# A change to a kernel

A Trainium2 kernel in raw Bass. Each change is traced through the code before it is run; then its result is given, and at the end why.

## The inputs

From the reference program:

~~~python
D_MODEL = 1024
BATCH = 1
SEQ = 256
DEPTH = 2
N_A = DEPTH // 2
N_B = DEPTH - N_A
CONV_WIDTH = 31
N_HEADS = 8
HEAD_DIM = 64
V_DIM = 2 * HEAD_DIM
QK_WIDTH = 2 * N_HEADS * HEAD_DIM
V_WIDTH = N_HEADS * V_DIM
N_BUCKETS = 32
MAX_DISTANCE = 128
Q_BLOCK = 128
N_EXPERTS = 16
N_GROUPS = 4
EXPERTS_PER_GROUP = N_EXPERTS // N_GROUPS
TOP_K = 2
D_EXPERT = 512
ALPHA = (2.0 * DEPTH) ** 0.25
BETA = (8.0 * DEPTH) ** -0.25
LN_EPS = 1e-5
DEPTH_2 = 1
N_META = 16
SSD_HEAD_DIM = 64
SSD_INNER = D_MODEL
SSD_HEADS = SSD_INNER // SSD_HEAD_DIM
SSD_GROUPS = 2
SSD_STATE = 128
SSD_CONV = 4
CHUNK = 128
SB_HEAD_DIM = 64
SB_WIDTH = D_MODEL
SB_HEADS = SB_WIDTH // SB_HEAD_DIM
MIX_WIDTH = SSD_INNER + SB_WIDTH
D_FF = 256 * ((8 * D_MODEL // 3 + 255) // 256)
FFN_CONV = 3
EPS = 1e-6
XBC_WIDTH = SSD_INNER + 2 * SSD_GROUPS * SSD_STATE
OFF_Z = 0
OFF_XBC = OFF_Z + SSD_INNER
OFF_DT = OFF_XBC + XBC_WIDTH
OFF_Q = OFF_DT + SSD_HEADS
OFF_K = OFF_Q + SB_WIDTH
OFF_V = OFF_K + SB_WIDTH
def setup_inputs(seed=0):
    out = dict(first_inputs(seed))
    for name, value in second_inputs(seed + 1).items():
        if name != "x":
            out[name + "_2"] = value
    return out
def setup_inputs(seed=0):
    import zlib
    import numpy as np
    out = dict(_drawn_inputs(seed))
    spreads = {}
    factors = {'b_subln_g': 2.852, 'ssd_conv_b_2': 6.832, 'ffn_conv_b_2': 8.0}
    for name, (base, spread) in spreads.items():
        noise = np.random.default_rng([zlib.crc32(name.encode()), seed]).standard_normal(out[name].shape)
        drawn = base * np.exp(spread * noise) if base else spread * noise
        out[name] = __import__('jax').numpy.asarray(drawn.astype(out[name].dtype))
    for name, factor in factors.items():
        out[name] = (out[name] * factor).astype(out[name].dtype)
    return out
~~~

## The kernel

This version passes the check below. Parts that the changes do not touch are left out, as marked.

~~~python
import math
from contextlib import ExitStack
import numpy as np
import concourse.bass as bass
from concourse import mybir
ARENA = 16640
F32 = mybir.dt.float32
ALU = mybir.AluOpType
ACT = mybir.ActivationFunctionType
AX_X = mybir.AxisListType.X
P = 128
D = 1024
KC = D // P
SEQ = 256
META = 16
L = META + SEQ
DEPTH = 2
ALPHA = (2.0 * DEPTH) ** 0.25
LN_EPS = 1e-5
TAPS = 31
HEADS, HD = 8, 64
N_BUCKETS, MAX_DISTANCE = 32, 128
LAMBDA_INIT = 0.8 - 0.6 * math.exp(-0.3 * 1)
MASKED = -1e30
EXPERTS, GROUPS, PER_GROUP, DE = 16, 4, 4, 512
RING = 6
BANKS = 4
# ... lines 28 to 46 left out
]
VEC_COL = {}
for _tile, _rows in enumerate(VEC_ROWS):
    _at = 0
    for _name, _first, _n in _rows:
        VEC_COL.setdefault(_name, _tile * P + _at)
        _at += _n
# ... lines 54 to 60 stand in the diff
    ("ffn_T", 6), ("up", 2 * FC),
]
def first_jobs():
    at, out = 0, {}
    for name, n in JOBS:
        out[name] = at
        at += n
# ... lines 68 to 84 left out
        self.eng, self.sem, self.n = eng, sem, 0
# ... lines 86 to 89 left out
def program(nc, a, out, stop=None):
    ctx = ExitStack()
    def sb(name, *shape):
        return ctx.enter_context(nc.sbuf_tensor(name, list(shape), F32))
    def sem(name):
        return ctx.enter_context(nc.semaphore(name))
    FJ = first_jobs()
    ring = sb("ring", P, RING, 4096)
    x_nat = sb("x_nat", P, 3, D)
    xT = sb("xT", P, KC, L)
# ... lines 100 to 106 left out
    eps_cols = sb("eps_cols", P, 2)
# ... lines 108 to 114 left out
    small = sb("small", P, 64)
    stats = sb("stats", P, 3, 2, 6)
    arena = sb("arena", P, ARENA)
    psum = ctx.enter_context(nc.psum_tensor("psum", [P, 8, 512], F32))
    rel_scratch = nc.dram_tensor("rel_scratch", (HEADS, 3 * P), F32).ap()
    slot_loaded = [sem(f"slot_loaded{i}") for i in range(RING)]
    job_done = sem("job_done")
    bank_free = [sem(f"bank_free{i}") for i in range(BANKS)]
# ... lines 123 to 128 left out
    var_ready, std_ready = sem("var_ready"), sem("std_ready")
    dve_step, act_step = Chain(nc.vector, sem("dve_step")), Chain(nc.scalar, sem("act_step"))
    pool_step = Chain(nc.gpsimd, sem("pool_step"))
    def carve(at, *shape):
        n = int(np.prod(shape))
        assert at + n <= ARENA, (at, n)
        flat = arena[:, at:at + n]
        if len(shape) == 1:
            return flat
        names = "abcd"[:len(shape)]
        return flat.rearrange(f"p ({' '.join(names)}) -> p {' '.join(names)}", **dict(zip(names, shape)))
# ... lines 140 to 142 left out
    def bank(j):
        return psum[:, j % BANKS, :]
    def take_bank(j):
        if j >= BANKS:
            nc.tensor.wait_ge(bank_free[j % BANKS], j // BANKS)
    def job_ready(eng, j):
        eng.wait_ge(job_done, j + 1)
# ... lines 150 to 152 left out
    def products(dst, pairs):
        for n, (lhsT, rhs) in enumerate(pairs):
            last = nc.tensor.matmul(dst, lhsT, rhs, start=(n == 0), stop=(n == len(pairs) - 1))
        return last
    def columns_of(w, at, n=512):
        return w[:, at:at + n].rearrange("(k p) n -> p k n", p=P)
    units = []
    def add_units(name, srcs, last_jobs):
        first = len(units)
        for s, j in zip(srcs, last_jobs):
            units.append((s, ("job", j)))
        unit_at[name] = first
    unit_at = {}
# ... lines 166 to 168 left out
    add_units("pw2", [columns_of(a["a_w_pw2"][0], c) for c in (0, 512)], [FJ["pw2"] + n for n in (1, 3)])
# ... lines 170 to 175 left out
    def add_moe(layer):
        unit_at[f"moe{layer}"] = len(units)
        for e in range(EXPERTS):
            first = group_first(layer, e // PER_GROUP)
            units.append((("gate", layer, e), ("job", first + IN_GROUP["G", e % PER_GROUP])))
            units.append((("up", layer, e), ("job", first + IN_GROUP["U", e % PER_GROUP])))
# ... lines 182 to 190 stand in the diff
    add_units("w_z", [columns_of(w_in, c) for c in (0, 512)], [FJ["z"] + n for n in (3, 7)])
    add_units("w_xbc", [columns_of(w_in, OFF_XBC + c) for c in (0, 512, 1024)], [FJ["xbc"] + n for n in (3, 7, 11)])
    unit_at["w_sb_q"], unit_at["w_sb_k"] = len(units), len(units) + 2
    for n in range(4):
        units.append((columns_of(w_in, (OFF_Q, OFF_K)[n // 2] + 512 * (n % 2)), ("qk", 4 * n + 4)))
    add_units("w_sb_v", [columns_of(w_in, OFF_V + c) for c in (0, 512)], [FJ["sb_v"] + n for n in (3, 7)])
    add_units("w_out", [columns_of(w_out[part * D:part * D + D], half * 512) for half in range(2) for part in range(2)],
              [FJ["w_out"] + n for n in (3, 3, 7, 7)])
    add_units("w_up", [(columns_of(w_up, 2 * P * n, 2 * P), columns_of(w_up, D_FF + 2 * P * n, 2 * P))
                       for n in range(FC // 2)], [FJ["up"] + 4 * n + 3 for n in range(FC // 2)])
    unit_at["w_down"] = len(units)
# ... lines 202 to 207 left out
    slots, before, landed = [], [], []
    for u in range(len(units)):
        if u < unit_at["w_sb_q"]:
            slots.append(u % RING)
        else:
            others = [s % RING for s in range(unit_at["w_sb_q"], unit_at["w_sb_q"] + RING)
                      if s % RING not in (q_slot, k_slot)]
            slots.append(others[(u - unit_at["w_sb_q"]) % len(others)])
        same = [v for v in range(u) if slots[v] == slots[u]]
        before.append(same[-1] if same else None)
        src = units[u][0]
        dmas = 2 if isinstance(src, tuple) and not isinstance(src[0], str) else 1
        landed.append((landed[same[-1]] if same else 0) + 16 * dmas)
    def slot(u):
        return ring[:, slots[u], :]
    def slot_k(u, n=512):
        return slot(u).rearrange("p (k n) -> p k n", n=n)
    def unit_ready(u):
# ... lines 226 to 231 stand in the diff
        def slot_freed(u, i=0):
            if before[u] is None:
                return
# ... lines 235 to 240 stand in the diff
                sp.wait_ge(down_ready, free[1])
            else:
                sp.wait_ge(down_done[free[1]], free[2] + PER_GROUP * i)
        def load(u, src, dst=None):
            sp.dma_start(slot_k(u) if dst is None else dst, src).then_inc(slot_loaded[slots[u]], 16)
        def load_expert(u, kind, layer, e):
            if kind == "down":
                src = a["moe_w_down"][layer, e if isinstance(e, int) else bass.ds(e, 1)]
                src = src.rearrange("(k p) n -> p k n" if isinstance(e, int) else "a (k p) n -> p (a k) n", p=P)
                load(u, src, slot_k(u, D))
# ... lines 251 to 254 left out
        sp.dma_start(x_nat[:, 1:3, :], a["x"][0].rearrange("(t p) n -> p t n", p=P)).then_inc(x_loaded, 16)
        sp.wait_ge(rows_sent, 1)
# ... lines 257 to 270 left out
        while u < until:
# ... lines 272 to 284 left out
            elif isinstance(src, tuple):
                for side in range(2):
                    sp.dma_start(slot_k(u)[:, :, side * 256:side * 256 + 256], src[side]).then_inc(
# ... lines 288 to 307 left out
    def transposes_pe(first, tiles, src, ready=None):
        j = first
        for t in tiles:
            n = TILE_N[t]
            if ready is not None:
                ready(t)
            for half in range(2):
                take_bank(j)
                for c in range(4):
                    at = (4 * half + c) * P
                    last = nc.tensor.transpose(bank(j)[:, c * P:c * P + n], src(t)[0:n, at:at + P], ident[0:n, 0:n])
                last.then_inc(job_done, 1)
                j += 1
    def transposes_out(first, tiles, dst, gain=None):
        act = nc.scalar
        j = first
        for t in tiles:
            n, at = TILE_N[t], TILE_AT[t]
            for half in range(2):
                job_ready(act, j)
                src = bank(j).rearrange("p (c t) -> p c t", c=4)[:, :, 0:n]
                if gain is None:
                    act.activation(dst[:, 4 * half:4 * half + 4, at:at + n], src, ACT.Copy).then_inc(
                        bank_free[j % BANKS], 1)
                else:
                    for c in range(4):
                        last = act.activation(dst[:, 4 * half + c, at:at + n], src[:, c, :], ACT.Copy,
                                              scale=column(gain, 4 * half + c))
                    last.then_inc(bank_free[j % BANKS], 1)
                j += 1
    def load_norm(k, gain, bias=None):
        act = nc.scalar
        norm_count[k % 2] += 32
        act.dma_start(norm_rows[:, k % 2, 0, :], gain.partition_broadcast(P)).then_inc(norm_loaded[k % 2], 16)
        b = gain if bias is None else bias
        act.dma_start(norm_rows[:, k % 2, 1, :], b.partition_broadcast(P)).then_inc(norm_loaded[k % 2], 16)
    rsqrt_n = [0]
# ... lines 345 to 353 stand in the diff
    def reciprocal_of(dve, values, n):
        dve.wait_ge(std_ready, n)
        dve_step(dve.reciprocal(values, values))
    def layer_norm(k, name, normed, last=False):
        mean_var = small[:, 2:6].rearrange("p (t s) -> p t s", s=2)
        root = next_sqrt()
        @block.vector
        def _(dve):
# ... lines 362 to 366 left out
            for t in (1, 2):
                dve_last = dve.bn_aggr(small[:, 2 * t:2 * t + 2], stats[:, t, :, :])
            dve_last.then_inc(var_ready, 1)
            reciprocal_of(dve, mean_var[:, :, 1], root)
            for t in (1, 2):
                dve_step(dve.tensor_scalar(x_nat[:, t, :], x_nat[:, t, :], small[:, 2 * t:2 * t + 1],
                                           small[:, 2 * t + 1:2 * t + 2], ALU.subtract, ALU.mult))
# ... lines 374 to 380 stand in the diff
        def _(pe):
            transposes_pe(FJ[name], (1, 2), lambda t: x_nat[:, t, :], lambda t: pe.wait_ge(normed, t))
        @block.scalar
        def _(act):
            transposes_out(FJ[name], (1, 2), xT)
    def project_natural(first, u0, lhs, tiles, k_chunks, bias=None):
        j = first
        for half in range(2):
            unit_ready(u0 + half)
            for t in tiles:
                n, at = TILE_N[t], TILE_AT[t]
                take_bank(j)
# ... lines 393 to 395 left out
                products(bank(j)[0:n, :], pairs).then_inc(job_done, 1)
                j += 1
    def project_turned(first, parts, turned, tiles=(0, 1, 2)):
        for half in range(2):
            chunks = range(4 * half, 4 * half + 4)
            for i, (*part_units, src, ready) in enumerate(parts):
# ... lines 402 to 404 left out
                for c in chunks:
# ... lines 406 to 412 left out
                    if i == len(parts) - 1:
                        last.then_inc(job_done, 1)
        j = first + KC
        for half in range(2):
            all_read_out(nc.tensor, first + 4 * half + 4)
            for t in tiles:
# ... lines 419 to 423 left out
                last.then_inc(job_done, 1)
                j += 1
    def turned_in(first, turned, function=ACT.Copy):
        for c in range(KC):
            job_ready(nc.scalar, first + c)
            nc.scalar.activation(turned[:, c, :], bank(first + c)[:, 0:L], function).then_inc(
                bank_free[(first + c) % BANKS], 1)
    def add_residual(first, tiles=(1, 2)):
# ... lines 432 to 442 left out
    lam_rows, subln_rows = carve(14628, 4, HD), carve(14884, 2 * HD)
# ... lines 444 to 451 left out
    def constants():
# ... lines 453 to 473 left out
        def _(act):
            act.wait_ge(rows_cleared, 1)
            for tile, parts in enumerate(VEC_ROWS):
                at = 0
                for name, first, n in parts:
                    src = a[name]
                    src = src.rearrange("a b (c p) -> (a b c) p" if len(src.shape) == 3 else "a (c p) -> (a c) p", p=P)
                    act.dma_start(rows[at:at + n, tile, :], src[first:first + n, :]).then_inc(consts_loaded, 16)
# ... lines 482 to 491 left out
            act.dma_start(x_nat[0:META, 0, :], a["meta_tokens_2"]).then_inc(inputs_loaded, 16)
            act.dma_start(lam_rows[:, :, :], a["b_lambda"][0].partition_broadcast(P)).then_inc(inputs_loaded, 16)
            act.dma_start(subln_rows, a["b_subln_g"][0].partition_broadcast(P)).then_inc(inputs_loaded, 16)
# ... lines 495 to 498 left out
            act.activation(vec[:, :], bank(FJ["vec"]), ACT.Copy).then_inc(bank_free[FJ["vec"] % BANKS], 1)
            transposes_out(FJ["conv_xT"], (1, 2), xT)
        @block.tensor
        def _(pe):
# ... lines 503 to 507 left out
            last.then_inc(job_done, 1)
# ... lines 509 to 513 left out
    squares = carve(4500, KC, SEQ)
    sig = carve(6600, 2, SEQ)
    mean_b, rstd_b = carve(7200, SEQ), carve(7500, SEQ)
# ... lines 517 to 523 left out
    def diagonal(eng, n):
# ... lines 525 to 531 left out
        eng.activation(diags[:, n % DIAGS, :], ident[:, :], ACT.Copy,
                       scale=column("a_w_dw", (n % TAPS) * KC + chunk)).then_inc(diag_made, 1)
# ... lines 534 to 536 left out
    def conformer():
        root = next_sqrt()
        @block.tensor
        def _(pe):
            for n in range(KC):
# ... lines 542 to 549 left out
                last.then_inc(job_done, 1)
            pe.wait_ge(inputs_loaded, INPUT_DMAS * 16)
            take_bank(FJ["iota"])
            products(bank(FJ["iota"])[:, 0:P], [(ones[:, :], upto[:, :])]).then_inc(job_done, 1)
            take_bank(FJ["relb"])
            products(bank(FJ["relb"])[0:HEADS, 0:3 * P], [(rel_w[:, :], buckets)]).then_inc(job_done, 1)
            for i, c in enumerate(PE_CHUNKS):
# ... lines 557 to 559 left out
                for tap in range(TAPS):
# ... lines 561 to 564 left out
                    last.then_inc(taps_used if tap < TAPS - 1 else job_done, 1)
# ... lines 566 to 569 left out
            products(bank(j)[:, 0:SEQ], [(ones[:, :], conv[:, c, :]) for c in range(KC)]).then_inc(job_done, 1)
# ... lines 571 to 573 left out
            products(bank(j)[:, 0:SEQ], [(ones[:, :], squares[:, c, :]) for c in range(KC)]).then_inc(job_done, 1)
            pe.wait_ge(act_ready, KC)
            j = FJ["pw2"]
            for half in range(2):
                unit_ready(unit_at["pw2"] + half)
                for t in (0, 1):
# ... lines 580 to 582 left out
                    products(bank(j), pairs).then_inc(job_done, 1)
                    j += 1
        @block.gpsimd
        def _(pool):
            c = POOL_CHUNK
            pool.wait_ge(glu_ready, c + 1)
            for tap in range(TAPS):
                src, w = glu[:, c, tap:tap + SEQ], column("a_w_dw", tap * KC + c)
                if tap == 0:
                    pool.tensor_scalar(conv[:, c, :], src, w, column("a_b_dw", c), ALU.mult, ALU.add).then_inc(
# ... lines 593 to 600 left out
                pool.tensor_tensor(conv[:, c, :], conv[:, c, :], term, ALU.add).then_inc(pool_tap, 1)
        @block.scalar
        def _(act):
            for n in range(DIAGS):
                diagonal(act, n)
            for n in range(KC):
# ... lines 607 to 610 left out
                act.activation(sig[:, n % 2, :], bank(j)[:, SEQ:2 * SEQ], ACT.Sigmoid,
                               bias=column("a_b_pw1", KC + n)).then_inc(sig_ready, 1)
            job_ready(act, FJ["iota"])
            act.activation(counting[:, :], bank(FJ["iota"])[:, 0:P], ACT.Copy).then_inc(
                bank_free[FJ["iota"] % BANKS], 1)
            job_ready(act, FJ["relb"])
            act.activation(by_distance[:, 0:SEQ], bank(FJ["relb"])[0:HEADS, 0:SEQ], ACT.Copy).then_inc(
# ... lines 618 to 620 left out
            def taps_out(i):
                j, c = FJ["conv"] + i, PE_CHUNKS[i]
                job_ready(act, j)
                act.activation(conv[:, c, :], bank(j)[:, 0:SEQ], ACT.Identity, bias=column("a_b_dw", c)).then_inc(
                    bank_free[j % BANKS], 1)
            for n in range(DIAGS, len(PE_CHUNKS) * TAPS):
                if n >= TAPS and n % TAPS == 12:
                    taps_out(n // TAPS - 1)
                diagonal(act, n)
            taps_out(len(PE_CHUNKS) - 1)
# ... lines 631 to 637 stand in the diff
                               scale=column("a_ln_g", c)).then_inc(act_ready, 1)
        @block.vector
        def _(dve):
            dve_step(dve.memset(glu[:, :, 0:PAD], 0.0))
            def gated(n):
                j = FJ["glu"] + n
                dve.wait_ge(sig_ready, n + 1)
                dve.scalar_tensor_tensor(glu[:, n, PAD:PAD + SEQ], bank(j)[:, 0:SEQ], column("a_b_pw1", n),
                                         sig[:, n % 2, :], ALU.add, ALU.mult).then_inc(glu_ready, 1)
# ... lines 647 to 680 left out
            dve.tensor_copy(rstd_b, bank(j)[:, 0:SEQ]).then_inc(var_ready, 1)
# ... lines 682 to 707 left out
    def route(layer):
# ... lines 709 to 717 left out
        def _(dve):
# ... lines 719 to 721 left out
            dve.tensor_tensor(sel, aff, router_b[:, :].unsqueeze(1).broadcast_to([P, 2, EXPERTS]),
                              ALU.add).then_inc(bank_free[J % BANKS], 1)
# ... lines 724 to 727 left out
            first = True
            for hi in range(PER_GROUP):
                for lo in range(hi):
                    dve.tensor_tensor(pair, sg[:, :, :, lo], sg[:, :, :, hi], ALU.add)
                    dve_step(dve.tensor_tensor(cmp, sg[:, :, :, lo], sg[:, :, :, hi], ALU.is_ge))
                    if first:
                        dve.tensor_copy(group_score, pair)
                        first = False
# ... lines 736 to 767 left out
        def _(pe):
# ... lines 769 to 773 left out
            last.then_inc(job_done, 1)
# ... lines 775 to 779 left out
            products(bank(J + 1)[:, 2 * GROUPS:3 * GROUPS],
                     [(ones[:, :], won[:, 0, :]), (ones[:, :], won[:, 1, :])]).then_inc(job_done, 1)
# ... lines 782 to 787 left out
    def overflow(layer):
# ... lines 789 to 797 left out
        def _(pe):
            def body():
                pe.nop().then_inc(w_free, 1)
                with pe.Fori(0, EXPERTS) as i:
# ... lines 802 to 809 left out
                    for n in range(2):
                        pe.wait_ge(w_loaded, i * 48 + 16 * (n + 1))
                        w = over_w.rearrange("p (k n) -> p k n", n=512)
                        products(psum[:, n, :], [(tokens[:, k, :], w[:, k, :]) for k in range(KC)]).then_inc(w_free, 1)
# ... lines 814 to 833 left out
        def _(act):
            def body():
                with act.Fori(0, EXPERTS) as i:
# ... lines 837 to 846 left out
                    act.activation(seatsT[:, 0, :], psum[:, 3, 0:2 * P], ACT.Copy).then_inc(tokens_out, 1)
                    load(1, "moe_w_up", DE)
                    act.activation(silu_g[:, 0, :], psum[:, 0, :], ACT.Silu).then_inc(silu_out, 1)
                    load(2, "moe_w_down", D)
                    act.wait_ge(turned, i + 1)
                    act.activation(hidT[:, 0, :], psum[:, 2, :], ACT.Copy).then_inc(hidT_out, 1)
                    act.wait_ge(w_free, i * 3 + 4)
                    act.activation(over_y.rearrange("p (b n) -> p b n", b=2), psum[:, 4:6, :], ACT.Copy).then_inc(
# ... lines 855 to 857 left out
        def _(dve):
            def body():
                dve.tensor_copy(over_slots.rearrange("p t (g e) -> p t g e", g=GROUPS),
                                slot_of.unsqueeze(3).broadcast_to([P, 2, GROUPS, PER_GROUP]))
                dve.tensor_scalar(over_hi, counting[:, :], float(P), None, ALU.add).then_inc(added, 1)
# ... lines 863 to 882 left out
    def experts(layer):
# ... lines 884 to 893 left out
        def done(eng, j, i=0):
            eng.wait_ge(job_done, j + 1 + i * GROUP_JOBS)
        def read_out(eng, j, i=0):
            eng.wait_ge(bank_free[j % BANKS], j // BANKS + 1 + i * (GROUP_JOBS // BANKS))
        def next_group_jobs(g):
            if g == 0:
                return B, B + 1, B + 2, B + 3
            first = group_first(layer, g - 1)
            return tuple(first + IN_GROUP[x] for x in (("X", 0), ("X", 1), ("R", 0), ("S", 0)))
        @block.vector
        def _(dve):
# ... lines 905 to 926 left out
            with dve.Fori(0, GROUPS - 1) as i:
                dve.wait_ge(job_done, group_first(layer, 0) + i * GROUP_JOBS)
# ... lines 929 to 936 left out
            for t in range(2):
                for half in range(2):
                    job_ready(dve, j)
                    dve.tensor_tensor(x_nat[:, t + 1, half * 512:half * 512 + 512],
                                      base[:, t, half * 512:half * 512 + 512], bank(j), ALU.add).then_inc(
# ... lines 942 to 944 left out
        def _(act):
# ... lines 946 to 949 left out
            def turned(j, e, i):
                done(act, j, i)
                act.activation(hidT[:, e % 2, :], bank(j), ACT.Copy).then_inc(bank_free[j % BANKS], 1)
            def gathered(jobs, g, i=0):
                for half in range(2):
                    j = jobs[half]
                    done(act, j, i)
                    act.activation(tokens[:, 4 * half:4 * half + 4, :], bank(j).rearrange("p (c s) -> p c s", c=4),
                                   ACT.Copy).then_inc(bank_free[j % BANKS], 1)
                j = jobs[3]
                done(act, j, i)
                dst = seatsT[:, g, :] if isinstance(g, int) else seatsT[:, bass.ds(g, 1), :]
                src = bank(j)[:, 0:2 * P] if isinstance(g, int) else bank(j)[:, 0:2 * P].unsqueeze(1)
                act.activation(dst, src, ACT.Copy).then_inc(bank_free[j % BANKS], 1)
            def summed(g):
                act.wait_ge(down_done[layer], g * PER_GROUP + PER_GROUP)
                dst = y_all[:, g, :] if isinstance(g, int) else y_all[:, bass.ds(g, 1), :]
                src = psum[:, SUM[0]:SUM[1] + 1, :].rearrange("p b n -> p (b n)")
                act.activation(dst, src if isinstance(g, int) else src.unsqueeze(1), ACT.Copy).then_inc(sum_free, 1)
# ... lines 969 to 986 left out
        def _(pe):
            def free(j, i=0):
# ... lines 989 to 991 left out
            def fetch(jobs, n, i=0):
                pe.wait_ge(seats_ready, n)
                for half in range(2):
                    free(jobs[half], i)
                    gather(half, bank(jobs[half])).then_inc(job_done, 1)
                free(jobs[2], i)
                products(bank(jobs[2])[:, 0:PER_GROUP], [(seats[:, t, :], gate_cell[:, t, :]) for t in range(2)]
                         ).then_inc(job_done, 1)
# ... lines 1000 to 1002 left out
                last.then_inc(job_done, 1)
            def up_gate(kind, e, i, g=0):
# ... lines 1005 to 1008 left out
                products(bank(j), [(tokens[:, k, :], slot_k(u)[:, k, :]) for k in range(KC)]).then_inc(job_done, 1)
            def turn(j, e, i, g=0):
# ... lines 1011 to 1014 left out
                last.then_inc(job_done, 1)
# ... lines 1016 to 1027 left out
            def group(i, g=0):
                first, second, _, _ = next_group_jobs(g)
# ... lines 1030 to 1052 left out
            for t in range(2):
                for half in range(2):
                    take_bank(j)
                    products(bank(j), [(seatsT[:, n, t * P:t * P + P], y_all[:, n, half * 512:half * 512 + 512])
                                       for n in range(GROUPS)]).then_inc(job_done, 1)
# ... lines 1058 to 1079 left out
    kT, qT = carve(0, KC, SEQ), carve(2048, KC, SEQ)
    v_nat = carve(4096, 2, D)
    bias = carve(6144, HEADS, SEQ)
    o_nat = carve(8192, 2, D)
    oT = carve(10240, KC, L)
    probs, mixed, mixedT = carve(12416, 2, 2, SEQ), carve(13440, 2, SEQ), carve(13952, 2, SEQ)
    neg_lam = small[:, 8:9]
    bias_loaded = sem("bias_loaded")
# ... lines 1088 to 1095 stand in the diff
            for kind, m in (("scores", n), ("turn", n - 1), ("values", n - 2)):
                if 0 <= m < PAIRS:
                    order[kind, m] = FJ["att_heads"] + len(order)
        return order
    AJ = att_jobs()
    @stage
    def attention():
# ... lines 1103 to 1126 stand in the diff
                    pe.matmul(bank(j)[:, comp * SEQ:comp * SEQ + keys], flip, bias[:, h, SEQ - keys:SEQ],
                              start=True, stop=False)
                    last = pe.matmul(bank(j)[:, comp * SEQ:comp * SEQ + keys], qT[rows, c, b * P:b * P + P],
# ... lines 1130 to 1136 stand in the diff
                for kb in range(b + 1):
# ... lines 1138 to 1144 stand in the diff
                products(bank(j)[:, 0:P], [(mixedT[:, n % 2, kb * P:kb * P + P], v_nat[:, kb, h * P:h * P + P])
                                           for kb in range(b + 1)]).then_inc(job_done, 1)
# ... lines 1147 to 1158 stand in the diff
        def _(act):
# ... lines 1160 to 1175 stand in the diff
                    act.wait_ge(mixed_ready, n - 1)
                for comp in range(2):
                    m = 16 + 4 * (n % 2) + comp
                    last = act.activation(probs[:, n % 2, comp, 0:keys], bank(j)[:, comp * SEQ:comp * SEQ + keys],
                                          ACT.Exp, bias=small[:, m:m + 1], accum_out=small[:, m + 2:m + 3])
                last.then_inc(probs_ready, 1)
# ... lines 1182 to 1188 stand in the diff
                    job_ready(act, AJ["values", n - 2])
# ... lines 1190 to 1203 stand in the diff
            pairs = lam_rows[:, :, :].rearrange("p (a b) d -> p a b d", b=2)
            dve_step(dve.tensor_tensor(lam_rows[:, 0:2, :], pairs[:, :, 0, :], pairs[:, :, 1, :], ALU.mult))
            dve.tensor_reduce(small[:, 10:12], lam_rows[:, 0:2, :], AX_X, ALU.add).then_inc(lam_summed, 1)
            for half in range(2):
                for t in range(2):
                    j = FJ["att_v"] + 2 * half + t
                    job_ready(dve, j)
                    dve.tensor_copy(v_nat[:, t, half * 512:half * 512 + 512], bank(j)).then_inc(
                        bank_free[j % BANKS], 1)
            dve.wait_ge(lam_exp, 1)
# ... lines 1214 to 1220 stand in the diff
                src = bank(j).rearrange("p (c k) -> p c k", c=2)[:, :, 0:keys]
# ... lines 1222 to 1228 stand in the diff
                dve_step(dve.tensor_scalar(small[:, m + 1:m + 2], small[:, m + 1:m + 2], neg_lam, None, ALU.mult))
                if n >= 2:
                    job_ready(dve, AJ["turn", n - 2])
                dve_step(dve.tensor_scalar(mixed[:, n % 2, 0:keys], probs[:, n % 2, 0, 0:keys], small[:, m:m + 1],
                                           None, ALU.mult))
                dve.scalar_tensor_tensor(mixed[:, n % 2, 0:keys], probs[:, n % 2, 1, 0:keys],
# ... lines 1235 to 1244 stand in the diff
                if n < PAIRS:
                    row_max(n)
                if 1 <= n <= PAIRS:
# ... lines 1248 to 1265 stand in the diff
    @stage
    def ffn_norm1():
        layer_norm(3, "ffn1_xT", normed[3], last=True)
    ALL = (0, 1, 2)
    def rms(name, tiles, src, dst, scaled, root):
        lo, hi = 48 + tiles[0], 48 + tiles[-1] + 1
        cleared, summed = sem(f"{name}_cleared"), sem(f"{name}_summed")
        @block.scalar
        def _(act):
            if name in ("ssd_norm", "ffn_post"):
                act.preload_act_table(ACT.Sqrt)
            act.wait_ge(cleared, 1)
            for t in tiles:
                n = TILE_N[t]
                act_last = act.activation(dst(t)[0:n], src(t)[0:n], ACT.Square,
                                          accum_out=small[0:n, 48 + t:49 + t])
            act_last.then_inc(summed, 1)
            act.wait_ge(summed, 1)
            act.activation(small[:, lo:hi], small[:, lo:hi], ACT.Sqrt, bias=eps_cols[:, 1:2],
                           scale=1.0 / D).then_inc(std_ready, 1)
        @block.vector
        def _(dve):
            dve.memset(small[:, lo:hi], 1.0).then_inc(cleared, 1)
# ... lines 1289 to 1293 left out
    def rms_to_T(name, job_name, src, dst, dstT, gain, pe_first=None, act_between=None):
# ... lines 1295 to 1299 left out
        block.tensor(lambda pe: transposes_pe(FJ[job_name], ALL, dst, lambda t: pe.wait_ge(scaled, t + 1)))
# ... lines 1301 to 1325 left out
    def qk_copy(n):
        nc.scalar.wait_ge(qk_done, n + 1)
        dst, scale = (sqT, 0.125) if n < KC else (skT, 1.0)
        nc.scalar.activation(dst[:, n % KC, :], psum[:, BANKS + n % 4, 0:L], ACT.Copy, scale=scale).then_inc(qk_out, 1)
# ... lines 1330 to 1334 left out
    def inner():
        @block.tensor
        def _(pe):
            project_turned(FJ["z"], [(unit_at["w_z"], unit_at["w_z"] + 1, xT, None)], zT)
            for c in range(XC):
# ... lines 1340 to 1342 left out
                products(bank(j)[:, 0:L], [(slot_k(u)[:, k, (c % 4) * P:(c % 4) * P + P], xT[:, k, :])
                                           for k in range(KC)]).then_inc(job_done, 1)
# ... lines 1345 to 1350 left out
            last.then_inc(job_done, 1)
# ... lines 1352 to 1354 left out
        def _(act):
            turned_in(FJ["z"], zT, ACT.Silu)
            j = FJ["z"] + KC
            for half in range(2):
                for t in ALL:
                    n = TILE_N[t]
                    job_ready(act, j)
                    act.activation(zs[0:n, t, half * 512:half * 512 + 512], bank(j)[0:n, :], ACT.Copy).then_inc(
# ... lines 1363 to 1365 left out
            for c in range(XC):
                j = FJ["xbc"] + c
                job_ready(act, j)
                act.activation(xraw[:, c, XPAD:XPAD + L], bank(j)[:, 0:L], ACT.Copy).then_inc(in_ready, 1)
# ... lines 1370 to 1382 left out
        def _(dve):
# ... lines 1384 to 1407 left out
            dve.scalar_tensor_tensor(dt_e, dt_m, -2.0, dt_v, ALU.mult, ALU.add).then_inc(dt_pos, 1)
            dve.wait_ge(dt_exp, 1)
            dve.tensor_scalar(dt_w, dt_e, 1.0, None, ALU.add).then_inc(dt_one, 1)
# ... lines 1411 to 1453 left out
    def ssd():
        @block.tensor
        def _(pe):
            for c in ALL:
# ... lines 1458 to 1462 left out
                products(bank(j)[0:n, SSD_HEADS:2 * SSD_HEADS], [(upto[0:n, 0:n], a_c)]).then_inc(job_done, 1)
# ... lines 1464 to 1468 left out
                last.then_inc(job_done, 1)
                for half in range(2):
# ... lines 1471 to 1475 left out
                    last.then_inc(job_done, 1)
# ... lines 1477 to 1480 left out
                last.then_inc(job_done, 1)
                for q in range(4):
# ... lines 1483 to 1485 left out
                    products(bank(j)[:, 0:4 * n].rearrange("p (h l) -> p h l", h=4),
                             [(ones[0:n, :], steps[0:n, q % 2, :, 0:n])]).then_inc(job_done, 1)
# ... lines 1488 to 1662 left out
    def stick_breaking():
        @block.tensor
        def _(pe):
# ... lines 1666 to 1690 left out
            def values(h):
                dst = sb_values(h)
# ... lines 1693 to 1798 left out
    def project_out():
        root = next_sqrt()
# ... lines 1801 to 1949 left out
~~~

## The check

Each version is built for the chip and then run in the instruction-level simulator with its race detector on. The run must end, and the outputs must be finite and agree with the reference within bounds. A version can fail by a data race, a semaphore race, a deadlock, NaN or inf, wrong values, a read of memory that it has not written, or a refusal by the build. The simulator fills memory that was never written with NaN and refuses most reads of bytes that still belong to an earlier tile.

## Change 1, to the kernel above

~~~diff
--- before.py
+++ after.py
@@ -54,7 +54,7 @@
 JOBS = [
     ("vec", 1), ("conv_xT", 4), ("glu", 8), ("iota", 1), ("relb", 1), ("conv", 2), ("conv_mean", 1), ("conv_var", 1), ("pw2", 4), ("mix0_xT", 4),
     ("route0", 2), ("moe0", 68), ("ffn0_xT", 4),
-    ("att_k", 8), ("att_v", 4), ("att_q", 8), ("att_heads", 3 * 16), ("att_T", 4), ("att_o", 4),
+    ("att_v", 4), ("att_heads", 3 * 16), ("att_T", 4), ("att_o", 4),
     ("mix1_xT", 4), ("route1", 2), ("moe1", 68), ("ffn1_xT", 0),
     ("pre_xT", 6), ("z", 14), ("xbc", XC), ("dt", 1), ("ssd", 3 * 11 + 2 * 2 + 2 * 2), ("y_T", 6),
     ("sb_v", 14), ("sb_heads", 0), ("w_out", 14),
@@ -182,9 +182,10 @@
             units.append((("down", layer, e), ("down", layer, e + 1)))
     add_moe(0)
     w_kv, w_q, w_o = a["w_kv"], a["b_w_q"][0], a["b_w_o"][0]
-    add_units("w_k", [columns_of(w_kv, c) for c in (0, 512)], [FJ["att_k"] + n for n in (3, 7)])
     add_units("w_v", [columns_of(w_kv, c) for c in (D, D + 512)], [FJ["att_v"] + n for n in (1, 3)])
-    add_units("w_q", [columns_of(w_q, c) for c in (0, 512)], [FJ["att_q"] + n for n in (3, 7)])
+    unit_at["w_kq"] = len(units)
+    for n in range(4):
+        units.append((columns_of((w_kv, w_q)[n // 2], 512 * (n % 2)), ("kq", 13 + n)))
     add_units("w_o", [columns_of(w_o, c) for c in (0, 512)], [FJ["att_o"] + n for n in (1, 3)])
     add_moe(1)
     w_in, w_out, w_up, w_down = a["w_in_2"][0], a["w_out_2"][0], a["w_up_2"][0], a["w_down_2"][0]
@@ -226,6 +227,7 @@
         nc.tensor.wait_ge(slot_loaded[slots[u]], landed[u])
     block = ctx.enter_context(nc.Block())
     down_done = [sem("down_done0"), sem("down_done1")]
+    kq_done, kq_out = sem("kq_done"), sem("kq_out")
     qk_done, qk_out, down_ready = sem("qk_done"), sem("qk_out"), sem("down_ready")
     @block.sync
     def _(sp):
@@ -235,6 +237,8 @@
             free = units[before[u]][1]
             if free[0] == "job":
                 sp.wait_ge(job_done, free[1] + 1 + GROUP_JOBS * i)
+            elif free[0] == "kq":
+                sp.wait_ge(kq_done, free[1])
             elif free[0] == "qk":
                 sp.wait_ge(qk_done, free[1])
             elif free[0] == "w_down":
@@ -345,9 +349,11 @@
     def next_sqrt():
         rsqrt_n[0] += 1
         return rsqrt_n[0]
-    def sqrt_of(act, values, scale, eps, n):
+    variances = [0]
+    def sqrt_of(act, values, scale, eps):
         act.preload_act_table(ACT.Sqrt)
-        act.wait_ge(var_ready, n)
+        variances[0] += 1
+        act.wait_ge(var_ready, variances[0])
         p = values.shape[0]
         bias = eps_cols[0:p, 0:1] if eps == LN_EPS else eps_cols[0:p, 1:2]
         act.activation(values, values, ACT.Sqrt, bias=bias, scale=scale).then_inc(std_ready, 1)
@@ -374,7 +380,7 @@
                 dve_step(dve.tensor_tensor(x_nat[:, t, :], x_nat[:, t, :], norm_rows[:, k % 2, 0, :], ALU.mult))
                 dve.tensor_tensor(x_nat[:, t, :], x_nat[:, t, :], norm_rows[:, k % 2, 1, :], ALU.add).then_inc(
                     normed, 1)
-        block.scalar(lambda act: sqrt_of(act, mean_var[:, :, 1], 1.0, LN_EPS, root))
+        block.scalar(lambda act: sqrt_of(act, mean_var[:, :, 1], 1.0, LN_EPS))
         if last:
             return
         @block.tensor
@@ -631,7 +637,7 @@
             act.wait_ge(rel_written, 16)
             act.wait_ge(centred, 1)
             act.activation(squares[:, :, :], conv[:, :, :], ACT.Square).then_inc(squared, 1)
-            sqrt_of(act, rstd_b, 1.0 / D, LN_EPS, root)
+            sqrt_of(act, rstd_b, 1.0 / D, LN_EPS)
             act.wait_ge(conv_normed, 1)
             for c in range(KC):
                 act.activation(conv[:, c, :], conv[:, c, :], ACT.Silu, bias=column("a_ln_b", c),
@@ -1088,8 +1094,24 @@
     lam_summed, lam_exp = sem("lam_summed"), sem("lam_exp")
     max_ready, probs_ready, mixed_ready, mixedT_ready, o_ready = (
         sem("max_ready"), sem("probs_ready"), sem("mixed_ready"), sem("mixedT_ready"), sem("o_ready"))
-    o_squared, o_summed, o_normed = sem("o_squared"), sem("o_summed"), sem("o_normed")
+    o_squared, o_normed = sem("o_squared"), sem("o_normed")
+    squares_o = carve(10240, P)
     PAIRS = 2 * HEADS
+    def block_head(n):
+        return n % 2, n // 2
+    def kq_products(p):
+        m, i = p // 4, p % 4
+        unit_ready(unit_at["w_kq"] + i)
+        if p >= 4:
+            nc.tensor.wait_ge(kq_out, p - 3)
+        products(psum[:, BANKS + i, 0:SEQ], [(slot_k(unit_at["w_kq"] + i)[:, k, m * P:m * P + P], xT[:, k, META:L])
+                                             for k in range(KC)]).then_inc(kq_done, 1)
+    def kq_copy(p):
+        m, i = p // 4, p % 4
+        nc.scalar.wait_ge(kq_done, p + 1)
+        dst, scale = (kT, 1.0) if i < 2 else (qT, HD ** -0.5)
+        nc.scalar.activation(dst[:, m + 4 * (i % 2), :], psum[:, BANKS + i, 0:SEQ], ACT.Copy,
+                             scale=scale).then_inc(kq_out, 1)
     def att_jobs():
         order = {}
         for n in range(PAIRS + 2):
@@ -1103,24 +1125,17 @@
         root = next_sqrt()
         @block.tensor
         def _(pe):
-            def channels(first, u0, src):
-                for c in range(KC):
-                    j = first + c
-                    if c % 4 == 0:
-                        unit_ready(u0 + c // 4)
-                    take_bank(j)
-                    products(bank(j)[:, 0:SEQ], [(slot_k(u0 + c // 4)[:, k, (c % 4) * P:(c % 4) * P + P],
-                                                  src[:, k, META:L]) for k in range(KC)]).then_inc(job_done, 1)
-            channels(FJ["att_k"], unit_at["w_k"], xT)
             project_natural(FJ["att_v"], unit_at["w_v"], xT, (1, 2), KC)
-            channels(FJ["att_q"], unit_at["w_q"], xT)
+            for p in range(4):
+                kq_products(p)
             pe.wait_ge(bias_loaded, 16)
             all_read_out(pe, FJ["att_heads"])
             def scores(n):
-                b, h = n // HEADS, n % HEADS
+                b, h = block_head(n)
                 keys = P * (b + 1)
                 j = AJ["scores", n]
                 take_bank(j)
+                pe.wait_ge(kq_out, 4 * (n // 4) + 4)
                 rows = slice(HD * (h % 2), HD * (h % 2) + HD)
                 for comp in range(2):
                     c = 4 * comp + h // 2
@@ -1130,7 +1145,7 @@
                                      kT[rows, c, 0:keys], start=False, stop=True)
                 last.then_inc(job_done, 1)
             def turn(n):
-                b = n // HEADS
+                b, _ = block_head(n)
                 j = AJ["turn", n]
                 take_bank(j)
                 pe.wait_ge(mixed_ready, n + 1)
@@ -1138,7 +1153,7 @@
                     last = pe.transpose(bank(j)[:, kb * P:kb * P + P], mixed[:, n % 2, kb * P:kb * P + P], ident[:, :])
                 last.then_inc(job_done, 1)
             def values(n):
-                b, h = n // HEADS, n % HEADS
+                b, h = block_head(n)
                 j = AJ["values", n]
                 take_bank(j)
                 pe.wait_ge(mixedT_ready, n + 1)
@@ -1147,12 +1162,13 @@
             for n in range(PAIRS + 2):
                 if n < PAIRS:
                     scores(n)
+                if n + 4 < PAIRS:
+                    kq_products(n + 4)
                 if 1 <= n <= PAIRS:
                     turn(n - 1)
                 if n >= 2:
                     values(n - 2)
-            pe.wait_ge(o_normed, 1)
-            transposes_pe(FJ["att_T"], (1, 2), lambda t: o_nat[:, t - 1, :])
+            transposes_pe(FJ["att_T"], (1, 2), lambda t: o_nat[:, t - 1, :], lambda t: pe.wait_ge(o_normed, t))
             all_read_out(pe, FJ["att_o"])
             project_natural(FJ["att_o"], unit_at["w_o"], oT, (1, 2), KC)
         @block.scalar
@@ -1160,16 +1176,12 @@
             act.wait_ge(rel_written, 16)
             skewed = bass.AP(rel_scratch.tensor, 0, [[1, P], [3 * P, HEADS], [1, SEQ]])
             act.dma_start(bias, skewed).then_inc(bias_loaded, 16)
-            for first, dst, scale in ((FJ["att_k"], kT, 1.0), (FJ["att_q"], qT, HD ** -0.5)):
-                for c in range(KC):
-                    j = first + c
-                    job_ready(act, j)
-                    act.activation(dst[:, c, :], bank(j)[:, 0:SEQ], ACT.Copy, scale=scale).then_inc(
-                        bank_free[j % BANKS], 1)
+            for p in range(4):
+                kq_copy(p)
             act.wait_ge(lam_summed, 1)
             act.activation(small[:, 10:12], small[:, 10:12], ACT.Exp).then_inc(lam_exp, 1)
             def exponentials(n):
-                keys = P * (n // HEADS + 1)
+                keys = P * (block_head(n)[0] + 1)
                 j = AJ["scores", n]
                 act.wait_ge(max_ready, n + 1)
                 if n >= 2:
@@ -1182,7 +1194,7 @@
                 act.wait_ge(probs_ready, n + 1)
                 act.nop().then_inc(bank_free[j % BANKS], 1)
             def turned(n):
-                keys = P * (n // HEADS + 1)
+                keys = P * (block_head(n)[0] + 1)
                 j = AJ["turn", n]
                 job_ready(act, j)
                 if n >= 2:
@@ -1190,14 +1202,27 @@
                 act.activation(mixedT[:, n % 2, 0:keys], bank(j)[:, 0:keys], ACT.Copy).then_inc(mixedT_ready, 1)
                 act.wait_ge(mixedT_ready, n + 1)
                 act.nop().then_inc(bank_free[j % BANKS], 1)
-            for n in range(PAIRS + 1):
+            def squares(n):
+                b, h = block_head(n)
+                job_ready(act, AJ["values", n])
+                if n:
+                    act.wait_ge(o_squared, n)
+                col = 32 + HEADS * b + h
+                act.activation(squares_o, bank(AJ["values", n])[:, 0:P], ACT.Square,
+                               accum_out=small[:, col:col + 1]).then_inc(o_squared, 1)
+            for n in range(PAIRS + 2):
                 if n < PAIRS:
                     exponentials(n)
-                if n >= 1:
+                if n + 4 < PAIRS:
+                    kq_copy(n + 4)
+                if 1 <= n <= PAIRS:
                     turned(n - 1)
-            act.wait_ge(o_ready, PAIRS)
-            act.activation(oT_flat, o_nat_flat, ACT.Square).then_inc(o_squared, 1)
-            sqrt_of(act, small[:, 32:48], 1.0 / (2 * HD), LN_EPS, root)
+                if n >= 2:
+                    squares(n - 2)
+            act.preload_act_table(ACT.Sqrt)
+            act.wait_ge(o_squared, PAIRS)
+            act.activation(small[:, 32:48], small[:, 32:48], ACT.Sqrt, bias=eps_cols[:, 0:1],
+                           scale=1.0 / (2 * HD)).then_inc(std_ready, 1)
             transposes_out(FJ["att_T"], (1, 2), oT)
         @block.vector
         def _(dve):
@@ -1214,7 +1239,7 @@
             dve_step(dve.tensor_tensor(neg_lam, small[:, 11:12], small[:, 10:11], ALU.subtract))
             dve_step(dve.tensor_scalar(neg_lam, neg_lam, -LAMBDA_INIT, None, ALU.add))
             def row_max(n):
-                keys = P * (n // HEADS + 1)
+                keys = P * (block_head(n)[0] + 1)
                 j = AJ["scores", n]
                 job_ready(dve, j)
                 m = 16 + 4 * (n % 2)
@@ -1222,7 +1247,7 @@
                 dve_step(dve.tensor_reduce(small[:, m:m + 2], src, AX_X, ALU.max))
                 dve.tensor_scalar(small[:, m:m + 2], small[:, m:m + 2], -1.0, None, ALU.mult).then_inc(max_ready, 1)
             def combine(n):
-                keys = P * (n // HEADS + 1)
+                keys = P * (block_head(n)[0] + 1)
                 m = 16 + 4 * (n % 2) + 2
                 dve.wait_ge(probs_ready, n + 1)
                 dve_step(dve.reciprocal(small[:, m:m + 2], small[:, m:m + 2]))
@@ -1235,10 +1260,11 @@
                                          small[:, m + 1:m + 2], mixed[:, n % 2, 0:keys], ALU.mult,
                                          ALU.add).then_inc(mixed_ready, 1)
             def values_out(n):
-                b, h = n // HEADS, n % HEADS
+                b, h = block_head(n)
                 j = AJ["values", n]
-                job_ready(dve, j)
-                dve.tensor_copy(o_nat[:, b, h * P:h * P + P], bank(j)[:, 0:P]).then_inc(o_ready, 1)
+                dve.wait_ge(o_squared, n + 1)
+                dve.scalar_tensor_tensor(o_nat[:, b, h * P:h * P + P], bank(j)[:, 0:P], 1.0 - LAMBDA_INIT,
+                                         subln_rows, ALU.mult, ALU.mult).then_inc(o_ready, 1)
                 dve.wait_ge(o_ready, n + 1)
                 dve.nop().then_inc(bank_free[j % BANKS], 1)
             for n in range(PAIRS + 2):
@@ -1248,18 +1274,13 @@
                     combine(n - 1)
                 if n >= 2:
                     values_out(n - 2)
-            dve.wait_ge(o_squared, 1)
-            dve.tensor_reduce(small[:, 32:48], oT_flat.rearrange("p (h d) -> p h d", d=P), AX_X,
-                              ALU.add).then_inc(var_ready, 1)
             reciprocal_of(dve, small[:, 32:48], root)
-            heads_of = o_nat_flat.rearrange("p (h d) -> p h d", d=P)
-            dve_step(dve.tensor_tensor(heads_of, heads_of, small[:, 32:48].unsqueeze(2).broadcast_to([P, 16, P]),
-                                       ALU.mult))
-            dve.scalar_tensor_tensor(heads_of, heads_of, 1.0 - LAMBDA_INIT,
-                                     subln_rows.unsqueeze(1).broadcast_to([P, 16, P]), ALU.mult,
-                                     ALU.mult).then_inc(o_normed, 1)
+            for b in range(2):
+                heads_of = o_nat[:, b, :].rearrange("p (h d) -> p h d", d=P)
+                rms = small[:, 32 + HEADS * b:32 + HEADS * b + HEADS]
+                dve.tensor_tensor(heads_of, heads_of, rms.unsqueeze(2).broadcast_to([P, HEADS, P]),
+                                  ALU.mult).then_inc(o_normed, 1)
             add_residual(FJ["att_o"])
-    o_nat_flat, oT_flat = arena[:, 8192:10240], arena[:, 10240:12288]
     @stage
     def mix_norm1():
         layer_norm(2, "mix1_xT", normed[2])
~~~

### Trace

**Step 1. Inventory, in diff order.**
- JOBS: `att_k` (8) and `att_q` (8) go; `att_v` (4) and `att_heads` (48) stay.
- Units: order is now `w_v` (2), `w_kq` (4), `w_o` (2), with free marks `("kq", 13 + n)`.
- Semaphores: `kq_done` and `kq_out` are new; `slot_freed` gets a branch.
- `sqrt_of` counts `var_ready` through `variances` instead of `root`; two call sites change.
- `o_summed` goes. `squares_o = carve(10240, P)`, `block_head`, `kq_products` and `kq_copy` are new; the last two use PSUM banks 4 to 7.
- PE: K/Q products spread over the head loop; `scores` waits on `kq_out`; transposes wait on `o_normed` per tile.
- ACT: `kq_copy` and `squares` in the loop, with `accum_out` into `small[:, 32:48]`; an inline Sqrt.
- DVE: `values_out` applies the gain; the final scaling is one op per block.
- `o_nat_flat` and `oT_flat` are removed.

**Step 2. Job numbers.** Sixteen jobs disappear, a multiple of BANKS = 4, so every later job keeps its bank. Both sides of `bank_free[j % BANKS] >= j // BANKS` drop by 4 per bank, matching the removed increments. The `att_v` jobs take the banks of `ffn0_xT`, which ACT frees.

**Step 3. Is xT complete when `project_natural` starts attention?** Before the change, the first K product read all of `xT[:, :, META:L]`, with `take_bank` alone printed ahead of it. Now `att_v` reads one tile of xT in the same place, so its demand is a subset of the old one. Any wait covering the full read lies in unprinted lines ahead of attention, and the diff removes none but the waits of `channels`. By the time `kq_products(0)` reads all of xT, the four `att_v` takes have waited for all four `ffn0_xT` jobs: jobs +0 to +3 each wait for `bank_free` of the job four earlier. That read is therefore closed by printed lines.

**Step 4. Ring.** The unit total stays 8, so later slots are unchanged. `w_o` 0 and 1 reuse the slots of `w_v` 0 and 1, freed by `att_v` jobs. The first four moe1 units reuse the kq slots. Unit i is last read at p = 12 + i, whose completion brings `kq_done` to 13 + i, exactly the mark. The Trainium skill's TensorE page says MATMULs complete in program order, so the count implies all earlier reads.

**Step 5. Indices.** For p = 4m + i, the weights are chunk m of unit i: K low, K high, Q low, Q high. `kq_copy` writes chunk `m + 4 * (i % 2)` of kT for i < 2, else of qT with the scale. `scores(n)` has h = n // 2 and c = 4·comp + h // 2, hence chunks n // 4 and 4 + n // 4. Its wait is `4 * (n // 4) + 4`: n = 0 needs 4, n = 4 needs 8, n = 15 needs 16. Each covers m = n // 4 in full.

**Step 6. Banks 4 to 7.** p = 4 waits for `kq_out >= 1`, the copy out of bank 4; p = 15 waits for 12, the copy of p = 11 in bank 7. Could moe0's ACT read of the SUM banks still be open at p = 0? Its result feeds `y_all`, the combining products, x_nat and then `normed`, on which PE waited. For moe1, `scores(12)` waited for 16, so every copy is finished before PE writes there again.

**Step 7. Deadlock.** PE iteration n runs scores(n), kq(n+4), turn(n-1), values(n-2). ACT runs exponentials(n), copy(n+4), turned(n-1), squares(n-2). DVE runs row_max(n), combine(n-1), values_out(n-2).
- Start: PE issues p 0..3, ACT copies them, then waits for `lam_summed`, which DVE gives before the v copies.
- Middle, n = 8: scores(8) takes the bank of values(4), freed by values_out(4) in DVE iteration 6. That needs squares(4) in ACT iteration 6, behind copy(10), whose product PE issued in iteration 6. scores(8) also needs copy 11, in ACT iteration 7, fed by PE iteration 7. turn(7) takes the bank of scores(7), and values(6) that of turn(6), released in ACT iterations 7.
- turn(7) needs combine(7) in DVE iteration 8, behind values_out(5), which needs squares(5) in ACT iteration 7 and values(5) in PE iteration 7.
- End: n = 17 leaves values(15), squares(15), values_out(15).

Every edge points backwards, so no cycle forms.

**Step 8. Do ACT and DVE collide on the values bank?** ACT reads after `job_ready`; DVE reads only after `dve.wait_ge(o_squared, n + 1)`, and frees the bank after `o_ready`. The accesses are serial, and PE cannot retake the bank before both.

**Step 9. Scratch and columns.** `squares_o` occupies 10240..10367, inside oT, clear of o_nat (ends 10240) and probs (from 12416). Successive writes wait for `o_squared >= n`. The first oT copy follows `wait_ge(o_squared, PAIRS)`. Columns 32 + 8b + h cover 32..47 once each, all written before Sqrt. The loop's Exp sums already reuse accumulator columns without clearing, so the output replaces old content.

**Step 10. Operands and arithmetic.** `scalar_tensor_tensor` takes one PSUM tensor, one immediate and `subln_rows` in SBUF, so the one-PSUM-input limit holds. Raw sums of squares come from PSUM before the gain; Sqrt uses 1/128 and LN_EPS as before. The result is o · (1 − λ) · g · rstd, the old product in another order.

**Step 11. `var_ready` and `std_ready`.** Attention no longer raises `var_ready`. The increments are conformer 1, mix0 2, ffn0 3, mix1 4, ffn1 5; `variances` yields 1 to 5 in ACT order. `std_ready` is still raised in attention, so `root` = 4 there matches. Whether hidden lines call `sqrt_of` with five arguments or use a removed name is not visible; the rms path shown writes its Sqrt inline.

**Step 12. Tail.** `reciprocal_of` ends with `dve_step`, so both scaling ops see finished values; each raises `o_normed` in order. Transposes wait for t = 1 and 2 and read `o_nat[:, t - 1, :]`, the block just finished. The last xT reader is kq p = 15; the `mix1_xT` copy follows a later PE job.

**Step 13. Weighing.** No fault is met. The riskiest new access is PE rewriting banks 4 to 7 amid ACT's copies, closed by `nc.tensor.wait_ge(kq_out, p - 3)`; next is the shared values bank, closed by the `o_squared` wait. Remaining doubt lies in unprinted uses of the removed names. The version is expected to pass.

Verdict before the run: it passes the check (chance of passing: 87 in 100).

### Result

The version passed the check.

## Why change 1 passed

A near version failed with a data race:

~~~text
PsumBankConflict: PSUM bank conflict (core 0): Activation READ(psum) and the earlier DVE READ(psum) both use PSUM bank 2, partitions 0-31, and nothing orders them: the earlier instruction is DVE instruction #324 and engine Activation is only synchronized with DVE instructions through #323.
[cut]
~~~

From that version to this one:

~~~diff
--- before.py
+++ after.py
@@ -350,7 +350,9 @@
         rsqrt_n[0] += 1
         return rsqrt_n[0]
-    def sqrt_of(act, values, scale, eps, n):
+    variances = [0]
+    def sqrt_of(act, values, scale, eps):
         act.preload_act_table(ACT.Sqrt)
-        act.wait_ge(var_ready, n)
+        variances[0] += 1
+        act.wait_ge(var_ready, variances[0])
         p = values.shape[0]
         bias = eps_cols[0:p, 0:1] if eps == LN_EPS else eps_cols[0:p, 1:2]
@@ -379,5 +381,5 @@
                 dve.tensor_tensor(x_nat[:, t, :], x_nat[:, t, :], norm_rows[:, k % 2, 1, :], ALU.add).then_inc(
                     normed, 1)
-        block.scalar(lambda act: sqrt_of(act, mean_var[:, :, 1], 1.0, LN_EPS, root))
+        block.scalar(lambda act: sqrt_of(act, mean_var[:, :, 1], 1.0, LN_EPS))
         if last:
             return
@@ -636,5 +638,5 @@
             act.wait_ge(centred, 1)
             act.activation(squares[:, :, :], conv[:, :, :], ACT.Square).then_inc(squared, 1)
-            sqrt_of(act, rstd_b, 1.0 / D, LN_EPS, root)
+            sqrt_of(act, rstd_b, 1.0 / D, LN_EPS)
             act.wait_ge(conv_normed, 1)
             for c in range(KC):
@@ -1261,9 +1263,8 @@
                 b, h = block_head(n)
                 j = AJ["values", n]
-                job_ready(dve, j)
+                dve.wait_ge(o_squared, n + 1)
                 dve.scalar_tensor_tensor(o_nat[:, b, h * P:h * P + P], bank(j)[:, 0:P], 1.0 - LAMBDA_INIT,
                                          subln_rows, ALU.mult, ALU.mult).then_inc(o_ready, 1)
                 dve.wait_ge(o_ready, n + 1)
-                dve.wait_ge(o_squared, n + 1)
                 dve.nop().then_inc(bank_free[j % BANKS], 1)
             for n in range(PAIRS + 2):
~~~

The riskiest place is the PSUM bank of each values job, which now has two readers on different engines. ACT squares it into `squares_o`, and DVE scales it into `o_nat`. In the passing version DVE reads only after `dve.wait_ge(o_squared, n + 1)`, and that count is raised by ACT's own read of the bank.

The near version let DVE start at `job_ready(dve, j)` and waited for `o_squared` only before freeing the bank. Both reads then hung on the same matmul. The message names that shape: Activation READ against DVE READ on bank 2, unordered. The job count puts `AJ["values", 0]` at 105 + 5 = 110, bank 2, so the pair is likely `squares(0)` and `values_out(0)`.

The deciding rule comes from the message and from the Trainium skill's PSUM page: two engines on one bank and quadrant collide, reads against reads included. On a chip that page gives error 1004 and mostly wrong data for the colliding reads (not run here).

The near version would also have stuck later (not run). Attention no longer raises `var_ready`, yet `act.wait_ge(var_ready, n)` still took `root`: `mix_norm1` would wait for 5 with only 4 raised. `variances` closes that.

The trace in hindsight. The forecast was right. Step 8 decided it: it named the values bank and the `o_squared` wait that puts DVE's read after ACT's, which is what the near version lacked. Step 11 closed the other risk, with `variances` giving 1 to 5 while `root` is 4 in attention.

The recount agrees: values(4) is at offset 17 and scores(8) at 21, one bank, and `kq_done` reaches 13 + i.



Step 3 rested partly on left-out lines for the first xT reads, and step 11 left hidden callers of `sqrt_of` open. The pass settles both for the checker. Step 13 ranked banks 4 to 7 above the values bank; the near run shows the values bank was where a close variant broke.

To carry over. When a change gives a PSUM bank a second reader on another engine, check that one read waits for the other's completion, not only that both finish before the bank is freed. When it removes an increment, recount every later wait on that semaphore.
